# A change to a kernel

A Trainium2 kernel in Tile. Each change is traced through the code before it is run; then its result is given, and at the end why.

## The reference

~~~python
import jax, jax.numpy as jnp
from jax import lax
import numpy as np
D_MODEL = 1024
BATCH = 1
SEQ = 256
DEPTH = 2
D_POOL = D_MODEL // 2
POOL_WINDOWS = (2, 4, 8, 16)
N_POOL_GROUPS = len(POOL_WINDOWS)
POOL_GROUP = D_POOL // N_POOL_GROUPS
D_ATTN = D_MODEL // 2
HEAD_DIM = 64
N_HEADS = D_ATTN // HEAD_DIM
DILATED_PATTERNS = ((128, 1), (512, 4), (2048, 16))
Q_BLOCK = 128
D_IN = D_POOL + 3 * D_ATTN
D_FF = 2816
N_EXPERTS = 8
TOP_K = 2
D_FF_EXPERT = 3584
EPS = 1e-6
N_DENSE = (DEPTH + 1) // 2
N_MOE = DEPTH // 2
kernel_name = "hybrid_pool_dilated_attn_moe_block"
def rmsnorm(x, g):
    xf = x.astype(jnp.float32)
    y = xf * lax.rsqrt(jnp.mean(xf * xf, axis=-1, keepdims=True) + EPS)
    return (y * g.astype(jnp.float32)).astype(x.dtype)
def pool_mixer(u, w_pool, pool_scale):
    B, S, _ = u.shape
    uf = u.astype(jnp.float32)
    c = jnp.concatenate([jnp.zeros((B, 1, D_POOL), jnp.float32), jnp.cumsum(uf, axis=1)], axis=1)
    t = jnp.arange(S)
    diffs = []
    for gi, w in enumerate(POOL_WINDOWS):
        sl = slice(gi * POOL_GROUP, (gi + 1) * POOL_GROUP)
        cg = c[..., sl]
        lo = jnp.maximum(t + 1 - w, 0)
        win_sum = cg[:, 1:] - cg[:, lo]
        cnt = (t + 1 - lo).astype(jnp.float32)[None, :, None]
        diffs.append(win_sum / cnt - uf[..., sl])
    d = jnp.stack(diffs, axis=2).astype(u.dtype)
    z = jnp.einsum('bsgc,gce->bsge', d, w_pool).reshape(B, S, D_POOL)
    return rmsnorm(z, pool_scale)
def dilated_attention(q, k, v):
    B, H, S, Dh = q.shape
    nb = S // Q_BLOCK
    scale = HEAD_DIM ** -0.5
    qb = q.reshape(B, H, nb, Q_BLOCK, Dh).transpose(2, 0, 1, 3, 4)
    def block(args):
        bi, qblk = args
        pos = bi * Q_BLOCK + jnp.arange(Q_BLOCK)
        outs, lses = [], []
        for window, dil in DILATED_PATTERNS:
            n_keys = window // dil + 1
            kidx = pos[:, None] - dil * jnp.arange(n_keys)[None, :]
            valid = kidx >= 0
            kidx = jnp.maximum(kidx, 0)
            kg = k[:, :, kidx]
            vg = v[:, :, kidx]
            s = jnp.einsum('bhqd,bhqjd->bhqj', qblk, kg).astype(jnp.float32) * scale
            s = jnp.where(valid[None, None], s, -jnp.inf)
            m = jnp.max(s, axis=-1, keepdims=True)
            p = jnp.exp(s - m)
            den = jnp.sum(p, axis=-1, keepdims=True)
            o = jnp.einsum('bhqj,bhqjd->bhqd', p, vg.astype(jnp.float32)) / den
            outs.append(o)
            lses.append(m + jnp.log(den))
        wts = jax.nn.softmax(jnp.concatenate(lses, axis=-1), axis=-1)
        o = jnp.einsum('bhqp,pbhqd->bhqd', wts, jnp.stack(outs, axis=0))
        return o.astype(q.dtype)
    ob = lax.map(block, (jnp.arange(nb), qb))
    return ob.transpose(1, 2, 0, 3, 4).reshape(B, H, S, Dh)
def hybrid_mixer(h, w_in, w_pool, pool_scale, attn_gain, w_out):
    B, S, _ = h.shape
    proj = h @ w_in
    u = proj[..., :D_POOL]
    q, k, v = jnp.split(proj[..., D_POOL:], 3, axis=-1)
    to_heads = lambda t: t.reshape(B, S, N_HEADS, HEAD_DIM).transpose(0, 2, 1, 3)
    y_a = pool_mixer(u, w_pool, pool_scale)
    o = dilated_attention(to_heads(q), to_heads(k), to_heads(v))
    y_b = rmsnorm(o.transpose(0, 2, 1, 3).reshape(B, S, D_ATTN), attn_gain)
    return jnp.concatenate([y_a, y_b], axis=-1) @ w_out
def swiglu(h, wg, wu, wd):
    return (jax.nn.silu(h @ wg) * (h @ wu)) @ wd
def moe_swiglu(h, w_router, wg, wu, wd):
    B, S, D = h.shape
    xt = h.reshape(-1, D)
    logits = (xt @ w_router).astype(jnp.float32)
    top_v, top_i = lax.top_k(logits, TOP_K)
    gates = jax.nn.softmax(top_v, axis=-1)
    gate = jnp.sum(jax.nn.one_hot(top_i, N_EXPERTS, dtype=jnp.float32) * gates[..., None], axis=1)
    y = jnp.zeros_like(xt)
    for e in range(N_EXPERTS):
        y = y + gate[:, e:e + 1].astype(xt.dtype) * swiglu(xt, wg[e], wu[e], wd[e])
    return y.reshape(B, S, D)
def setup_inputs(seed: int = 0) -> dict:
    key = jax.random.key(seed)
    ks = jax.random.split(key, 20)
    f32 = jnp.float32
    nrm = lambda k, shape, fan_in: jax.random.normal(k, shape, f32) * (fan_in ** -0.5)
    gain = lambda k, shape: 1.0 + 0.05 * jax.random.normal(k, shape, f32)
    return {
        "x": jax.random.normal(ks[0], (BATCH, SEQ, D_MODEL), f32),
        "norm_mix": gain(ks[1], (DEPTH, D_MODEL)),
        "w_in": nrm(ks[2], (DEPTH, D_MODEL, D_IN), D_MODEL),
        "w_pool": nrm(ks[3], (DEPTH, N_POOL_GROUPS, POOL_GROUP, POOL_GROUP), POOL_GROUP),
        "pool_scale": gain(ks[4], (DEPTH, D_POOL)),
        "attn_gain": gain(ks[5], (DEPTH, D_ATTN)),
        "w_out": nrm(ks[6], (DEPTH, D_MODEL, D_MODEL), D_MODEL),
        "norm_ffn": gain(ks[7], (DEPTH, D_MODEL)),
        "ffn_wg": nrm(ks[8], (N_DENSE, D_MODEL, D_FF), D_MODEL),
        "ffn_wu": nrm(ks[9], (N_DENSE, D_MODEL, D_FF), D_MODEL),
        "ffn_wd": nrm(ks[10], (N_DENSE, D_FF, D_MODEL), D_FF),
        "w_router": nrm(ks[11], (N_MOE, D_MODEL, N_EXPERTS), D_MODEL),
        "moe_wg": nrm(ks[12], (N_MOE, N_EXPERTS, D_MODEL, D_FF_EXPERT), D_MODEL),
        "moe_wu": nrm(ks[13], (N_MOE, N_EXPERTS, D_MODEL, D_FF_EXPERT), D_MODEL),
        "moe_wd": nrm(ks[14], (N_MOE, N_EXPERTS, D_FF_EXPERT, D_MODEL), D_FF_EXPERT),
        "final_norm": gain(ks[15], (D_MODEL,)),
    }
def reference(x, norm_mix, w_in, w_pool, pool_scale, attn_gain, w_out, norm_ffn,
              ffn_wg, ffn_wu, ffn_wd, w_router, moe_wg, moe_wu, moe_wd, final_norm):
    for l in range(DEPTH):
        h = rmsnorm(x, norm_mix[l])
        x = x + hybrid_mixer(h, w_in[l], w_pool[l], pool_scale[l], attn_gain[l], w_out[l])
        h = rmsnorm(x, norm_ffn[l])
        if l % 2 == 0:
            i = l // 2
            x = x + swiglu(h, ffn_wg[i], ffn_wu[i], ffn_wd[i])
        else:
            i = l // 2
            x = x + moe_swiglu(h, w_router[i], moe_wg[i], moe_wu[i], moe_wd[i])
    return rmsnorm(x, final_norm)
_drawn_inputs = setup_inputs
def setup_inputs(seed=0):
    import zlib
    import numpy as np
    out = dict(_drawn_inputs(seed))
    spreads = {}
    factors = {}
    for name, (base, spread) in spreads.items():
        noise = np.random.default_rng([zlib.crc32(name.encode()), seed]).standard_normal(out[name].shape)
        drawn = base * np.exp(spread * noise) if base else spread * noise
        out[name] = __import__('jax').numpy.asarray(drawn.astype(out[name].dtype))
    for name, factor in factors.items():
        out[name] = (out[name] * factor).astype(out[name].dtype)
    return out
~~~

## The kernel

This version passes the check below. Parts that the changes do not touch are left out, as marked.

~~~python
from contextlib import ExitStack
import numpy as np
import concourse.bass as bass
import concourse.tile as tile
from concourse import mybir
from concourse.bass import ds
from concourse._compat import with_exitstack
F32 = mybir.dt.float32
F32R = mybir.dt.float32r
BF16 = mybir.dt.bfloat16
I32 = mybir.dt.int32
AF = mybir.ActivationFunctionType
ALU = mybir.AluOpType
AX = mybir.AxisListType
P = 128
SEQ = 256
NT = 2
D = 1024
NK = 8
DEPTH = 2
NH = 8
HD = 64
NG = 4
D_FF = 2816
NFU = D_FF // 256
NE = 8
D_FFE = 3584
NC_E = D_FFE // 512
EPS = 1e-6
NEG = -1e30
PIECE = 2048
VROW = NH * 65 + 64
PAD = 16
HALF = PIECE // 2
RAW_BUFS = 9
MORE_BUFS = 5
SPLIT_BUFS = 4
XG_BUFS = 8
G_MIX = 0
G_FFN = 16
G_POOL = 32
G_ATTN = 40
G_END = 48
C_ID = 0
C_GAIN = 128
C_CT = C_GAIN + G_END
C_BIAS = C_CT + 384
C_INV = C_BIAS + 384
C_TRI = C_INV + 64
C_TIE = C_TRI + 128
C_FIN = C_CT
C_IOTA = C_FIN + D
C_END = C_IOTA + 128
@with_exitstack
def hybrid_kernel(ctx: ExitStack, tc: tile.TileContext, x_d, cst_d, fin_d, router_d,
                  wpool_d, win_d, wout_d, ffn_d, moe_d, out_d):
    nc = tc.nc
    const = ctx.enter_context(tc.tile_pool(name="const", bufs=1))
    ring = ctx.enter_context(tc.tile_pool(name="ring", bufs=RAW_BUFS))
    small = ctx.enter_context(tc.tile_pool(name="small", bufs=2))
    work = ctx.enter_context(tc.tile_pool(name="work", bufs=2))
    ps = ctx.enter_context(tc.tile_pool(name="ps", bufs=2, space=bass.MemoryType.PSUM))
    xs = const.tile([P, NT, D], F32, name="xs")
    cst = const.tile([P, C_END], F32, name="cst")
    router = const.tile([P, NK, NE], F32, name="router")
# ... lines 66 to 69 left out
    ident = cst[:, C_ID:C_ID + P]
    junk = const.tile([P, 512], BF16, name="junk")
    half = const.tile([P, 1], F32, name="half")
# ... lines 73 to 76 left out
    def nm(s):
        uid[0] += 1
        return f"{s}_{uid[0]}"
    def bank(tag, bufs):
        return ps.tile([P, 512], F32, tag=tag, name=nm("ps" + tag), bufs=bufs)
    def bank_a():
        return bank("A", 4)
    def bank_s():
        return bank("S", 2)
    def bank_t():
        return bank("T", 2)
    more = []
    turn = [0]
    def raw_tile():
        i = turn[0]
        turn[0] += 1
        if more and i % (RAW_BUFS + MORE_BUFS) >= RAW_BUFS:
            return more[0].tile([P, PIECE], F32, tag="more", name=nm("raw"), bufs=MORE_BUFS)
        return ring.tile([P, PIECE], F32, tag="raw", name=nm("raw"), bufs=RAW_BUFS)
    class Split:
        def __init__(self, src, eng=None):
            raw = raw_tile()
            nc.sync.dma_start(raw, src)
            self.parts = []
            for i in range(2):
                hi = ring.tile([P, HALF], F32R, tag="hi", name=nm("hi"), bufs=SPLIT_BUFS)
                lo = ring.tile([P, HALF], F32R, tag="lo", name=nm("lo"), bufs=SPLIT_BUFS)
                part = raw[:, i * HALF:(i + 1) * HALF]
                nc.scalar.activation(hi, part, AF.Copy)
                (eng or nc.vector).tensor_tensor(lo, part, hi.bitcast(F32), op=ALU.subtract)
                self.parts.append((hi, lo))
        def at(self, c0, n):
            i, c = divmod(c0, HALF)
            return tuple(v[:, c:c + n] for v in self.parts[i])
    stage = Split
    def mm3(out, x, w, first, last, x_moves=False):
        for i, (a, b) in enumerate(((x[0], w[0]), (x[1], w[0]), (x[0], w[1]))):
            lhs, rhs = (b, a) if x_moves else (a, b)
            nc.tensor.matmul(out, lhs, rhs, start=first and i == 0, stop=last and i == 2)
    def sumsq(ss, i, src, n):
        nc.scalar.activation(junk, src, AF.Square, scale=n ** -0.5, accum_out=ss[:, i:i + 1])
    def rstd_to(out, ss, parts):
        mean = small.tile([P, 1], F32, tag="mean", name=nm("mean"), bufs=4)
        if parts == 2:
            nc.vector.tensor_scalar(mean, ss[:, 0:1], ss[:, 1:2], EPS, op0=ALU.add, op1=ALU.add)
        else:
            nc.vector.tensor_scalar(mean, ss[:, 0:1], EPS, None, op0=ALU.add)
        nc.gpsimd.tensor_tensor(out, mean, half, op=ALU.pow)
    def new_ss():
        return small.tile([P, 2], F32, tag="ss", name=nm("ss"), bufs=4)
    def split_evac(hi, lo, src, g):
        if g is None:
            nc.scalar.activation(hi, src, AF.Copy)
            nc.vector.tensor_tensor(lo, src, hi.bitcast(F32), op=ALU.subtract)
        else:
            nc.scalar.activation(hi, src, AF.Copy, scale=g)
            nc.vector.scalar_tensor_tensor(lo, src, g, hi.bitcast(F32), op0=ALU.mult, op1=ALU.subtract)
    def gain(base, k):
        return gains[:, base + k:base + k + 1]
    def turned(src, nk, hi, lo, k0, t, gbase):
        for kb in range(0, nk, 4):
            pt = bank_t()
            for k in range(4):
                nc.tensor.transpose(pt[:, k * P:(k + 1) * P], src[:, (kb + k) * P:(kb + k + 1) * P], ident)
            for k in range(4):
                split_evac(hi[:, k0 + kb + k, t * P:(t + 1) * P], lo[:, k0 + kb + k, t * P:(t + 1) * P],
                           pt[:, k * P:(k + 1) * P], gain(gbase, kb + k))
    class Norm:
        def __init__(self):
            self.r = small.tile([P, NT], F32, tag="r", name=nm("r"), bufs=2)
        def of(self, t):
            return self.r[:, t:t + 1]
        def add(self, t, acc, prev):
            for nb in range(2):
                v = xs[:, t, nb * 512:(nb + 1) * 512]
                if prev is None:
                    nc.vector.tensor_tensor(v, v, acc[nb, t], op=ALU.add)
                else:
                    nc.vector.scalar_tensor_tensor(v, acc[nb, t], prev.of(t), v, op0=ALU.mult, op1=ALU.add)
        def stats(self, t):
            ss = new_ss()
            for nb in range(2):
                sumsq(ss, nb, xs[:, t, nb * 512:(nb + 1) * 512], D)
            rstd_to(self.of(t), ss, 2)
        def spread(self, pool):
            bank = bank_t()
            one = pool.tile([P, P], F32, tag="one", name=nm("one"), bufs=1)
            nc.gpsimd.memset(one, 1.0)
            for t in range(NT):
                diag = pool.tile([P, P], F32, tag="diag", name=nm("diag"), bufs=2)
                nc.vector.tensor_scalar(diag, ident, self.of(t), None, op0=ALU.mult)
                nc.tensor.matmul(bank[:, t * P:(t + 1) * P], one, diag, start=True, stop=True)
            bc = pool.tile([P, SEQ], F32, tag="rbc", name=nm("rbc"), bufs=1)
            nc.vector.tensor_copy(bc, bank[:, 0:SEQ])
            return bc.unsqueeze(1).to_broadcast([P, 2, SEQ])
    def tok(hi, lo, k, t):
        return hi[:, k, t * P:(t + 1) * P], lo[:, k, t * P:(t + 1) * P]
    def hpair(pool):
        return (pool.tile([P, NK, SEQ], F32R, tag="hh", name=nm("hh"), bufs=2),
                pool.tile([P, NK, SEQ], F32R, tag="hl", name=nm("hl"), bufs=2))
    def mixer(l, pool, norm, hh, hl):
        wpool = pool.tile([P, NG, P], F32, tag="wpool", name=nm("wpool"), bufs=1)
        va = pool.tile([P, NT, VROW], F32, tag="va", name=nm("va"), bufs=1)
        nc.gpsimd.memset(va, 1.0)
        up = pool.tile([P, NG, PAD + SEQ], F32, tag="up", name=nm("up"), bufs=1)
        nc.gpsimd.memset(up[:, :, 0:PAD], 0.0)
        qT = pool.tile([P, 4, SEQ], F32, tag="qT", name=nm("qT"), bufs=1)
        kT = pool.tile([P, 4, SEQ], F32, tag="kT", name=nm("kT"), bufs=1)
        def proj_t(piece, evac):
            w = stage(win_d[l, piece])
            pb = bank_a()
            for cb in range(2):
                for k in range(NK):
                    mm3(pb[:, cb * 256:(cb + 1) * 256], (hh[:, k, :], hl[:, k, :]), w.at(k * 256 + cb * P, P),
                        k == 0, k == NK - 1, x_moves=True)
            evac(pb.rearrange("p (c t) -> p c t", c=2))
        def scores(h):
# ... lines 194 to 200 left out
            m = small.tile([P, 2], F32, tag="m", name=nm("m"), bufs=4)
            nc.vector.tensor_reduce(m[:, 0:1], sb[:, 0:128], axis=AX.X, op=ALU.max)
            nc.vector.tensor_reduce(m[:, 1:2], sb[:, 128:384], axis=AX.X, op=ALU.max)
            nm_ = small.tile([P, 2], F32, tag="nm", name=nm("nm"), bufs=4)
            nc.vector.tensor_tensor(nm_, m, negr, op=ALU.mult)
            p = pool.tile([P, 512], F32, tag="p", name=nm("p"), bufs=4)
# ... lines 207 to 222 left out
        identb = pool.tile([P, P], BF16, tag="identb", name=nm("identb"), bufs=1)
        nc.vector.tensor_copy(identb, ident)
        biasb = pool.tile([P, 384], BF16, tag="biasb", name=nm("biasb"), bufs=1)
        nc.vector.tensor_copy(biasb, cst[:, C_BIAS:C_BIAS + 384])
        negr = small.tile([P, NT], F32, tag="negr", name=nm("negr"), bufs=2)
# ... lines 228 to 235 left out
        y = [pool.tile([P, D], F32, tag="xn", name=nm("y"), bufs=2) for t in range(NT)]
        for h in range(NH):
# ... lines 238 to 241 left out
            pm = pool.tile([P, 384], F32, tag="pm", name=nm("pm"), bufs=2)
# ... lines 243 to 247 left out
            rd = small.tile([P, 2], F32, tag="rd", name=nm("rd"), bufs=4)
# ... lines 249 to 253 left out
        yh, yl = hpair(pool)
        dT = up[:, :, PAD:]
        def y_part(k0, t, src, gbase):
            part = y[t][:, k0 * P:k0 * P + 512]
            ss = new_ss()
            sumsq(ss, 0, src, 512)
            r = small.tile([P, 1], F32, tag="ry", name=nm("ry"), bufs=4)
            rstd_to(r, ss, 1)
            nc.vector.tensor_scalar(part, src, r, None, op0=ALU.mult)
            turned(part, 4, yh, yl, k0, t, gbase)
        for g2 in range(2):
# ... lines 265 to 267 left out
            for step in range(2 * g2 + 2):
# ... lines 269 to 271 left out
                nxt = pool.tile([P, 2, PAD + SEQ], F32, tag=f"win{step % 2}", name=nm("win"), bufs=1)
# ... lines 273 to 279 left out
                head = pool.tile([P, PAD], F32, tag="head", name=nm("head"), bufs=2)
# ... lines 281 to 288 left out
        def out_proj(kh, nb, t, w):
            for k in range(4):
                kk = 4 * kh + k
                mm3(acc[nb, t], tok(yh, yl, kk, t), w.at(k * 512, 512), kk == 4, kk == 3)
# ... lines 293 to 298 left out
        for nb in range(2):
# ... lines 300 to 304 left out
    def dense_ffn(l, i, pool, norm, hh, hl):
        acc = {(nb, t): bank_a() for t in range(NT) for nb in range(2)}
        def gated(a, ub):
            nc.vector.tensor_tensor(a, a, ub, op=ALU.mult)
            return a
        def a_tile(n):
            return work.tile([P, 512], F32, tag="a", name=nm("a"), bufs=2)[:, 0:n]
        def parted(a):
            ah = pool.tile([P, 512], F32R, tag="p", name=nm("ah"), bufs=4)
            al = pool.tile([P, 512], F32R, tag="p", name=nm("al"), bufs=4)
            split_evac(ah, al, a, None)
            return ah, al
# ... lines 317 to 332 left out
        def up_unit(j):
# ... lines 334 to 346 left out
            return parted(gated(a, banks[1]))
        def down_part(j, parts, w, t):
            for kk in range(2):
                c = kk * 256 + t * P
                for nb in range(2):
                    mm3(acc[nb, t], (parts[0][:, c:c + P], parts[1][:, c:c + P]), w.at(kk * D + nb * 512, 512),
                        j == 0 and kk == 0, j == NFU - 1 and kk == 1)
        prev = first_unit()
# ... lines 355 to 363 left out
        last = [(NFU - 2 + n, (prev, parts)[n], stage(ffn_d[i, NFU - 2 + n, 2])) for n in range(2)]
        return acc, lambda t: [down_part(j, p, w, t) for j, p, w in last]
    def handover(pool, gbase, acc=None, close=None, prev=None):
        norm = Norm()
        hh, hl = hpair(pool)
        for t in range(NT):
            if close is not None:
                close(t)
                norm.add(t, acc, prev)
            turned(xs[:, t, :], NK, hh, hl, 0, t, gbase)
            norm.stats(t)
        return norm, hh, hl
    def moe(l, pool, acc, close):
        hnh = pool.tile([P, NT, D], F32R, tag="hnh", name="hnh", bufs=1)
        hnl = pool.tile([P, NT, D], F32R, tag="hnl", name="hnl", bufs=1)
        logits = pool.tile([P, NT, NE], F32, tag="logits", name="logits", bufs=1)
        sel = pool.tile([P, NT, NE], BF16, tag="sel", name="sel", bufs=1)
        tie = cst[:, C_TIE:C_TIE + 64].rearrange("p (e j) -> p e j", j=NE)
        norm = Norm()
        grouter = pool.tile([P, NK, NE], F32, tag="grouter", name="grouter", bufs=1)
        nc.vector.tensor_tensor(grouter, router, gains[:, G_FFN + l * NK:G_FFN + (l + 1) * NK].unsqueeze(2)
                                .to_broadcast([P, NK, NE]), op=ALU.mult)
        trib = pool.tile([P, P], BF16, tag="trib", name="trib", bufs=1)
        nc.gpsimd.tensor_copy(trib, cst[:, C_TRI:C_TRI + P])
        oneb = pool.tile([P, P], BF16, tag="oneb", name="oneb", bufs=1)
        nc.gpsimd.memset(oneb, 1.0)
        def route(t):
            xn = xs[:, t, :]
            lb = bank_s()
            for kb in range(0, NK, 4):
# ... lines 394 to 396 left out
                hk = work.tile([P, 512], F32, tag="a", name=nm("hk"), bufs=2)
# ... lines 398 to 405 left out
            lt = pool.tile([NE, P], F32, tag="lt", name=nm("lt"), bufs=2)
# ... lines 407 to 413 left out
            gt = pool.tile(shape, F32, tag="gt", name=nm("gt"), bufs=2)
            eq = pool.tile(shape, F32, tag="eq", name=nm("eq"), bufs=2)
# ... lines 416 to 419 left out
            rank = pool.tile([P, NE], F32, tag="rank", name=nm("rank"), bufs=2)
# ... lines 421 to 423 left out
        for t in range(NT):
            close(t)
            norm.add(t, acc, None)
            route(t)
        cb = bank_s()
        nc.tensor.matmul(cb[:, 0:8], trib, sel[:, 0, :], start=True, stop=True)
        nc.tensor.matmul(cb[:, 8:16], oneb, sel[:, 0, :], start=True, stop=False)
        nc.tensor.matmul(cb[:, 8:16], trib, sel[:, 1, :], start=False, stop=True)
        slot = pool.tile([P, NT, NE], F32, tag="slot", name="slot", bufs=1)
        nc.vector.tensor_tensor(slot, sel, cb[:, 0:16].rearrange("p (t e) -> p t e", e=NE), op=ALU.mult)
        def dispatch(pm, ns):
            xg = []
            for k in range(NK):
                gb = bank_t()
                n = 0
                for part in (hnh, hnl):
                    for t in range(NT):
                        nc.tensor.matmul(gb[:, 0:ns * P], part[:, t, k * P:(k + 1) * P], pm[:, t, 0:ns * P],
                                         start=n == 0, stop=n == 3)
                        n += 1
                xh = pool.tile([P, 2 * P], F32R, tag="xh", name=nm("xh"), bufs=XG_BUFS)
                xl = pool.tile([P, 2 * P], F32R, tag="xl", name=nm("xl"), bufs=XG_BUFS)
                split_evac(xh[:, 0:ns * P], xl[:, 0:ns * P], gb[:, 0:ns * P], gain(G_FFN + l * NK, k))
                xg.append((xh, xl))
            rb = bank_t()
            for col in range(ns):
                for t in range(NT):
                    nc.tensor.matmul(rb[:, col:col + 1], pm[:, t, col * P:(col + 1) * P].bitcast(F32), norm.of(t),
                                     start=t == 0, stop=t == NT - 1)
            rslot = pool.tile([P, 2], F32, tag="rslot", name=nm("rslot"), bufs=2)
            nc.vector.tensor_copy(rslot[:, 0:ns], rb[:, 0:ns])
            return xg, rslot
        def slot_mask(pm, t, col, slot_col):
            nc.vector.tensor_scalar(pm[:, t, col * P:(col + 1) * P], cst[:, C_IOTA:C_IOTA + P],
                                    slot_col, None, op0=ALU.is_equal)
        def combine(y, pm, col, gate_col, last=False):
            tb = bank_t()
            for t in range(NT):
                nc.tensor.transpose(tb[:, t * P:(t + 1) * P], pm[:, t, col * P:(col + 1) * P].bitcast(F32), ident)
            pT = pool.tile([P, NT * P], F32R, tag="pT", name=nm("pT"), bufs=1)
            nc.vector.tensor_copy(pT, tb[:, 0:NT * P])
            for nb in range(2):
                if last and nb:
                    yh, yl = [work.tile([P, 512], F32R, tag="a", name=nm("y"), bufs=2) for i in range(2)]
                else:
                    yh = pool.tile([P, 512], F32R, tag="ah", name=nm("yh"), bufs=1)
                    yl = pool.tile([P, 512], F32R, tag="al", name=nm("yl"), bufs=1)
                split_evac(yh, yl, y[nb], None)
                for t in range(NT):
                    sb = bank_t()
                    nc.tensor.matmul(sb, pT[:, t * P:(t + 1) * P], yh, start=True, stop=False)
                    nc.tensor.matmul(sb, pT[:, t * P:(t + 1) * P], yl, start=False, stop=True)
                    xv = xs[:, t, nb * 512:(nb + 1) * 512]
                    nc.vector.scalar_tensor_tensor(xv, sb, gate_col(t), xv, op0=ALU.mult, op1=ALU.add)
                    if last and nb:
                        final_stats(t)
        def up_chunk(src, xg, col, eng=None):
            pb = bank_a()
            for i in range(2):
                w = stage(src(i), eng)
                for k in range(4):
                    x = tuple(v[:, col * P:(col + 1) * P] for v in xg[4 * i + k])
                    mm3(pb, x, w.at(k * 512, 512), i == 0 and k == 0, i == 1 and k == 3)
            return pb
        def act_chunk(gb, ub, r):
            a = work.tile([P, 512], F32, tag="a", name=nm("a"), bufs=2)
            nc.scalar.activation(a, gb, AF.Silu, scale=r)
            nc.vector.tensor_tensor(a, a, ub, op=ALU.mult)
            return a
        def turn_chunk(a):
            tb = bank_t()
            for j in range(4):
                nc.tensor.transpose(tb[:, j * P:(j + 1) * P], a[:, j * P:(j + 1) * P], ident)
            ah = pool.tile([P, 512], F32R, tag="ah", name=nm("ah"), bufs=1)
            al = pool.tile([P, 512], F32R, tag="al", name=nm("al"), bufs=1)
            split_evac(ah, al, tb, None)
            return ah, al
        def down_chunk(src, y, ah, al, first, last):
            for i in range(2):
                w = stage(src(4 + i))
                for kk in range(2):
                    j = 2 * i + kk
                    for nb in range(2):
                        mm3(y[nb], (ah[:, j * P:(j + 1) * P], al[:, j * P:(j + 1) * P]),
                            w.at(kk * D + nb * 512, 512), first and j == 0, last and j == 3)
        prev = None
        def flush():
            nonlocal prev
            if prev is None:
                return
            a, src, c, y, done = prev
            ah, al = turn_chunk(a)
            down_chunk(src, y, ah, al, c == 0, c == NC_E - 1)
            if done is not None:
                done()
            prev = None
        def expert(e_src, xg, rslot, col, done):
            nonlocal prev
            y = None
            for c in range(NC_E):
                src = lambda i, c=c: e_src(c, i)
                gb = up_chunk(src, xg, col, nc.gpsimd if prev is None else None)
                turned = None
                if prev is not None:
                    turned = turn_chunk(prev[0])
                ub = up_chunk(lambda i, s=src: s(2 + i), xg, col)
                a = act_chunk(gb, ub, rslot[:, col:col + 1])
                if prev is not None:
                    _, psrc, pc, py, pdone = prev
                    down_chunk(psrc, py, *turned, pc == 0, pc == NC_E - 1)
                    if pdone is not None:
                        pdone()
                if c == 0:
                    y = [bank_s() for nb in range(2)]
                prev = (a, src, c, y, (lambda y=y: done(y)) if c == NC_E - 1 else None)
        def open_pair(ep):
            pm = pool.tile([P, NT, 2 * P], F32R, tag="pm", name=nm("pm"), bufs=2)
            for t in range(NT):
                for col in range(2):
                    slot_mask(pm, t, col, slot[:, t, 2 * ep + col:2 * ep + col + 1])
            return pm, *dispatch(pm, 2)
        pair = open_pair(0)
        nb_ = bank_t()
        for t in range(NT):
            nc.tensor.matmul(nb_[:, 0:NE], oneb, sel[:, t, :], start=t == 0, stop=t == NT - 1)
        most = pool.tile([P, 1], F32, tag="most", name="most", bufs=1)
        nc.vector.tensor_reduce(most, nb_[:, 0:NE], axis=AX.X, op=ALU.max)
        most_i = pool.tile([P, 1], I32, tag="most_i", name="most_i", bufs=1)
        nc.vector.tensor_copy(most_i, most)
        counts = pool.tile([P, NE], F32, tag="counts", name="counts", bufs=1)
        nc.vector.tensor_copy(counts, nb_[:, 0:NE])
        gate = pool.tile([P, NT, NE], F32, tag="gate", name="gate", bufs=1)
        mx = pool.tile([P, NT], F32, tag="mx", name="mx", bufs=1)
        nc.vector.tensor_reduce(mx, logits, axis=AX.X, op=ALU.max)
        dif = pool.tile([P, NT, NE], F32, tag="dif", name="dif", bufs=1)
# ... lines 559 to 561 left out
        den = pool.tile([P, NT], F32, tag="den", name="den", bufs=1)
        nc.vector.tensor_reduce(den, dif, axis=AX.X, op=ALU.add)
        rden = pool.tile([P, NT], F32, tag="rden", name="rden", bufs=1)
        nc.vector.reciprocal(rden, den)
        nc.vector.tensor_tensor(rden, rden, norm.r, op=ALU.mult)
        nc.vector.tensor_tensor(gate, dif, rden.unsqueeze(2).to_broadcast([P, NT, NE]), op=ALU.mult)
        nc.gpsimd.dma_start(fin, fin_d.partition_broadcast(P))
        for ep in range(NE // 2):
            pm, xg, rslot = pair if ep == 0 else open_pair(ep)
            for col in range(2):
                e = 2 * ep + col
                expert(lambda c, i, e=e: moe_d[e, c, i], xg, rslot, col,
                       lambda y, pm=pm, col=col, e=e: combine(y, pm, col, lambda t: gate[:, t, e:e + 1],
                                                                  last=e == NE - 1))
        flush()
        n_most = nc.values_load(most_i[0:1, 0:1], min_val=0, max_val=SEQ,
                                skip_runtime_bounds_check_because="a count of the 256 tokens")
        with tc.If(n_most > P):
            with tc.For_i(0, NE) as e:
                cnt = small.tile([P, 1], I32, tag="cnt", name="cnt")
# ... lines 582 to 584 left out
                with tc.If(n_e > P):
                    sg_ = small.tile([P, 2, NT], F32, tag="slot_gate", name="slot_gate")
                    for t in range(NT):
                        nc.vector.tensor_scalar(sg_[:, 0, t:t + 1], slot[:, t, ds(e, 1)], float(P), None, op0=ALU.subtract)
                        nc.vector.tensor_copy(sg_[:, 1, t:t + 1], gate[:, t, ds(e, 1)])
                    pm = pool.tile([P, NT, 2 * P], F32R, tag="pm", name="pm_over", bufs=2)
                    for t in range(NT):
                        slot_mask(pm, t, 0, sg_[:, 0, t:t + 1])
                    xg, rslot = dispatch(pm, 1)
                    expert(lambda c, i: moe_d[ds(e, 1), c, i].rearrange("a p d -> p (a d)"), xg, rslot, 0,
                           lambda y: combine(y, pm, 0, lambda t: sg_[:, 1, t:t + 1]))
                    flush()
            for t in range(NT):
                final_stats(t)
    fin = cst[:, C_FIN:C_FIN + D]
    rfin = const.tile([P, NT], F32, name="rfin")
    def final_stats(t):
        ss = new_ss()
        for nb in range(2):
            sumsq(ss, nb, xs[:, t, nb * 512:(nb + 1) * 512], D)
        rstd_to(rfin[:, t:t + 1], ss, 2)
    with tc.tile_pool(name="dense", bufs=2) as pool:
# ... lines 607 to 612 left out
    with tc.tile_pool(name="moe", bufs=2, reuse_waits="tile") as pool, \
            tc.tile_pool(name="more", bufs=MORE_BUFS, reuse_waits="tile") as extra:
        more.append(extra)
        moe(1, pool, acc, close)
    with tc.tile_pool(name="fin", bufs=4) as pool:
        for t in range(NT):
            for nb in range(2):
                cols = slice(nb * 512, (nb + 1) * 512)
                o = pool.tile([P, 512], F32, tag="o", name=nm("o"))
# ... lines 622 to 624 left out
def _constants():
    c = np.zeros((P, C_END), np.float32)
    i = np.arange(P)
    c[:, C_ID:C_ID + P] = np.eye(P)
    def mult(q, k):
        d = q - k
        n = (d <= 128).astype(np.int64) + (d % 4 == 0) + (d % 16 == 0)
        return np.where(d >= 0, n, 0)
# ... lines 633 to 643 left out
def _by_k(w, k0, nk, c0, ncol):
    return w[k0 * P:(k0 + nk) * P, c0:c0 + ncol].reshape(nk, P, ncol).transpose(1, 0, 2).reshape(P, nk * ncol)
def _layout(a):
    f = {n: np.asarray(v) for n, v in a.items()}
    cols = lambda v: v.reshape(-1, P).T
# ... lines 649 to 672 left out
    cst = _constants()
# ... lines 674 to 686 left out
def kernel(**inputs):
# ... lines 688 to 691 left out
    for name, v in _layout(inputs).items():
        v = np.ascontiguousarray(v)
        arrays[f"in_{name}"] = v
        args.append(nc.dram_tensor(f"in_{name}", v.shape, mybir.dt.from_np(v.dtype), kind="ExternalInput").ap())
    args.append(nc.dram_tensor("out", (SEQ, D), F32, kind="ExternalOutput").ap())
# ... lines 697 to 701 left out
~~~

## The check

Each version is built for the chip and then run in the instruction-level simulator with its race detector on. The run must end, and the outputs must be finite and agree with the reference within bounds. A version can fail by a data race, a semaphore race, a deadlock, NaN or inf, wrong values, a read of memory that it has not written, or a refusal by the build. The simulator fills memory that was never written with NaN and refuses most reads of bytes that still belong to an earlier tile. Tile gives a tile its slot at its first write; tiles of one tag take their slots in the order in which the code first writes them, while other ready work may be reordered; a deadlock over slots is found when the kernel is built.

## Change 1, to the kernel above

~~~diff
--- before.py
+++ after.py
@@ -11,6 +11,7 @@
 I32 = mybir.dt.int32
 AF = mybir.ActivationFunctionType
 ALU = mybir.AluOpType
+EngineType = mybir.EngineType
 AX = mybir.AxisListType
 P = 128
 SEQ = 256
@@ -36,6 +37,7 @@
 MORE_BUFS = 5
 SPLIT_BUFS = 4
 XG_BUFS = 8
+LOOKAHEAD = 3
 G_MIX = 0
 G_FFN = 16
 G_POOL = 32
@@ -94,17 +96,20 @@
             return more[0].tile([P, PIECE], F32, tag="more", name=nm("raw"), bufs=MORE_BUFS)
         return ring.tile([P, PIECE], F32, tag="raw", name=nm("raw"), bufs=RAW_BUFS)
     class Split:
-        def __init__(self, src, eng=None):
-            raw = raw_tile()
-            nc.sync.dma_start(raw, src)
-            self.parts = []
-            for i in range(2):
-                hi = ring.tile([P, HALF], F32R, tag="hi", name=nm("hi"), bufs=SPLIT_BUFS)
-                lo = ring.tile([P, HALF], F32R, tag="lo", name=nm("lo"), bufs=SPLIT_BUFS)
-                part = raw[:, i * HALF:(i + 1) * HALF]
-                nc.scalar.activation(hi, part, AF.Copy)
-                (eng or nc.vector).tensor_tensor(lo, part, hi.bitcast(F32), op=ALU.subtract)
-                self.parts.append((hi, lo))
+        def __init__(self, src, whole=True):
+            self.raw = raw_tile()
+            nc.sync.dma_start(self.raw, src)
+            self.parts = [None, None]
+            if whole:
+                for i in range(2):
+                    self.part(i)
+        def part(self, i):
+            hi = ring.tile([P, HALF], F32R, tag="hi", name=nm("hi"), bufs=SPLIT_BUFS)
+            lo = ring.tile([P, HALF], F32R, tag="lo", name=nm("lo"), bufs=SPLIT_BUFS)
+            v = self.raw[:, i * HALF:(i + 1) * HALF]
+            nc.scalar.activation(hi, v, AF.Copy)
+            nc.vector.tensor_tensor(lo, v, hi.bitcast(F32), op=ALU.subtract)
+            self.parts[i] = (hi, lo)
         def at(self, c0, n):
             i, c = divmod(c0, HALF)
             return tuple(v[:, c:c + n] for v in self.parts[i])
@@ -431,118 +436,195 @@
         nc.tensor.matmul(cb[:, 8:16], trib, sel[:, 1, :], start=False, stop=True)
         slot = pool.tile([P, NT, NE], F32, tag="slot", name="slot", bufs=1)
         nc.vector.tensor_tensor(slot, sel, cb[:, 0:16].rearrange("p (t e) -> p t e", e=NE), op=ALU.mult)
-        def dispatch(pm, ns):
-            xg = []
-            for k in range(NK):
-                gb = bank_t()
-                n = 0
-                for part in (hnh, hnl):
+        def slot_mask(pm, t, col, slot_col):
+            return nc.vector.tensor_scalar(pm[:, t, col * P:(col + 1) * P], cst[:, C_IOTA:C_IOTA + P],
+                                           slot_col, None, op0=ALU.is_equal)
+        class Dispatch:
+            def __init__(self, pm, ns):
+                self.pm, self.n = pm, ns * P
+                self.xg = []
+                self.banks = {}
+                self.rslot = pool.tile([P, 2], F32, tag="rslot", name=nm("rslot"), bufs=2)
+            def gather(self, j):
+                bank = self.banks[j] = bank_a()
+                for i in range(2):
+                    k = 2 * j + i
+                    n = 0
+                    for part in (hnh, hnl):
+                        for t in range(NT):
+                            nc.tensor.matmul(bank[:, i * 256:i * 256 + self.n], part[:, t, k * P:(k + 1) * P],
+                                             self.pm[:, t, 0:self.n], start=n == 0, stop=n == 3)
+                            n += 1
+            def evac(self, j):
+                bank = self.banks.pop(j)
+                for i in range(2):
+                    xh = pool.tile([P, 2 * P], F32R, tag="xh", name=nm("xh"), bufs=XG_BUFS)
+                    xl = pool.tile([P, 2 * P], F32R, tag="xl", name=nm("xl"), bufs=XG_BUFS)
+                    split_evac(xh[:, 0:self.n], xl[:, 0:self.n], bank[:, i * 256:i * 256 + self.n],
+                               gain(G_FFN + l * NK, 2 * j + i))
+                    self.xg.append((xh, xl))
+            def gather_scale(self):
+                self.rb = bank_t()
+                for col in range(self.n // P):
                     for t in range(NT):
-                        nc.tensor.matmul(gb[:, 0:ns * P], part[:, t, k * P:(k + 1) * P], pm[:, t, 0:ns * P],
-                                         start=n == 0, stop=n == 3)
-                        n += 1
-                xh = pool.tile([P, 2 * P], F32R, tag="xh", name=nm("xh"), bufs=XG_BUFS)
-                xl = pool.tile([P, 2 * P], F32R, tag="xl", name=nm("xl"), bufs=XG_BUFS)
-                split_evac(xh[:, 0:ns * P], xl[:, 0:ns * P], gb[:, 0:ns * P], gain(G_FFN + l * NK, k))
-                xg.append((xh, xl))
-            rb = bank_t()
-            for col in range(ns):
+                        nc.tensor.matmul(self.rb[:, col:col + 1], self.pm[:, t, col * P:(col + 1) * P].bitcast(F32),
+                                         norm.of(t), start=t == 0, stop=t == NT - 1)
+            def evac_scale(self):
+                nc.vector.tensor_copy(self.rslot[:, 0:self.n // P], self.rb[:, 0:self.n // P])
+            def whole(self):
+                for j in range(NK // 2):
+                    self.gather(j)
+                    self.evac(j)
+                self.gather_scale()
+                self.evac_scale()
+                return self
+        class Job:
+            def __init__(self, src, dsp, col, gate_col, last=False):
+                self.src, self.dsp, self.col, self.gate_col, self.last = src, dsp, col, gate_col, last
+                self.y = None
+                self.banks = {}
+            def turn_mask(self):
+                self.tb = bank_t()
                 for t in range(NT):
-                    nc.tensor.matmul(rb[:, col:col + 1], pm[:, t, col * P:(col + 1) * P].bitcast(F32), norm.of(t),
-                                     start=t == 0, stop=t == NT - 1)
-            rslot = pool.tile([P, 2], F32, tag="rslot", name=nm("rslot"), bufs=2)
-            nc.vector.tensor_copy(rslot[:, 0:ns], rb[:, 0:ns])
-            return xg, rslot
-        def slot_mask(pm, t, col, slot_col):
-            nc.vector.tensor_scalar(pm[:, t, col * P:(col + 1) * P], cst[:, C_IOTA:C_IOTA + P],
-                                    slot_col, None, op0=ALU.is_equal)
-        def combine(y, pm, col, gate_col, last=False):
-            tb = bank_t()
-            for t in range(NT):
-                nc.tensor.transpose(tb[:, t * P:(t + 1) * P], pm[:, t, col * P:(col + 1) * P].bitcast(F32), ident)
-            pT = pool.tile([P, NT * P], F32R, tag="pT", name=nm("pT"), bufs=1)
-            nc.vector.tensor_copy(pT, tb[:, 0:NT * P])
-            for nb in range(2):
-                if last and nb:
+                    nc.tensor.transpose(self.tb[:, t * P:(t + 1) * P],
+                                        self.dsp.pm[:, t, self.col * P:(self.col + 1) * P].bitcast(F32), ident)
+            def evac_mask(self):
+                self.pT = pool.tile([P, NT * P], F32R, tag="pT", name=nm("pT"), bufs=1)
+                nc.scalar.activation(self.pT, self.tb[:, 0:NT * P], AF.Copy)
+            def evac_y(self, nb):
+                if self.last and nb:
                     yh, yl = [work.tile([P, 512], F32R, tag="a", name=nm("y"), bufs=2) for i in range(2)]
                 else:
                     yh = pool.tile([P, 512], F32R, tag="ah", name=nm("yh"), bufs=1)
                     yl = pool.tile([P, 512], F32R, tag="al", name=nm("yl"), bufs=1)
-                split_evac(yh, yl, y[nb], None)
+                split_evac(yh, yl, self.y[nb], None)
+                self.yh, self.yl = yh, yl
+            def scatter(self, nb):
                 for t in range(NT):
-                    sb = bank_t()
-                    nc.tensor.matmul(sb, pT[:, t * P:(t + 1) * P], yh, start=True, stop=False)
-                    nc.tensor.matmul(sb, pT[:, t * P:(t + 1) * P], yl, start=False, stop=True)
-                    xv = xs[:, t, nb * 512:(nb + 1) * 512]
-                    nc.vector.scalar_tensor_tensor(xv, sb, gate_col(t), xv, op0=ALU.mult, op1=ALU.add)
-                    if last and nb:
-                        final_stats(t)
-        def up_chunk(src, xg, col, eng=None):
-            pb = bank_a()
-            for i in range(2):
-                w = stage(src(i), eng)
-                for k in range(4):
-                    x = tuple(v[:, col * P:(col + 1) * P] for v in xg[4 * i + k])
-                    mm3(pb, x, w.at(k * 512, 512), i == 0 and k == 0, i == 1 and k == 3)
-            return pb
-        def act_chunk(gb, ub, r):
-            a = work.tile([P, 512], F32, tag="a", name=nm("a"), bufs=2)
-            nc.scalar.activation(a, gb, AF.Silu, scale=r)
-            nc.vector.tensor_tensor(a, a, ub, op=ALU.mult)
-            return a
-        def turn_chunk(a):
-            tb = bank_t()
-            for j in range(4):
-                nc.tensor.transpose(tb[:, j * P:(j + 1) * P], a[:, j * P:(j + 1) * P], ident)
-            ah = pool.tile([P, 512], F32R, tag="ah", name=nm("ah"), bufs=1)
-            al = pool.tile([P, 512], F32R, tag="al", name=nm("al"), bufs=1)
-            split_evac(ah, al, tb, None)
-            return ah, al
-        def down_chunk(src, y, ah, al, first, last):
-            for i in range(2):
-                w = stage(src(4 + i))
-                for kk in range(2):
-                    j = 2 * i + kk
-                    for nb in range(2):
-                        mm3(y[nb], (ah[:, j * P:(j + 1) * P], al[:, j * P:(j + 1) * P]),
-                            w.at(kk * D + nb * 512, 512), first and j == 0, last and j == 3)
-        prev = None
-        def flush():
-            nonlocal prev
-            if prev is None:
-                return
-            a, src, c, y, done = prev
-            ah, al = turn_chunk(a)
-            down_chunk(src, y, ah, al, c == 0, c == NC_E - 1)
-            if done is not None:
-                done()
-            prev = None
-        def expert(e_src, xg, rslot, col, done):
-            nonlocal prev
-            y = None
-            for c in range(NC_E):
-                src = lambda i, c=c: e_src(c, i)
-                gb = up_chunk(src, xg, col, nc.gpsimd if prev is None else None)
-                turned = None
-                if prev is not None:
-                    turned = turn_chunk(prev[0])
-                ub = up_chunk(lambda i, s=src: s(2 + i), xg, col)
-                a = act_chunk(gb, ub, rslot[:, col:col + 1])
-                if prev is not None:
-                    _, psrc, pc, py, pdone = prev
-                    down_chunk(psrc, py, *turned, pc == 0, pc == NC_E - 1)
-                    if pdone is not None:
-                        pdone()
-                if c == 0:
-                    y = [bank_s() for nb in range(2)]
-                prev = (a, src, c, y, (lambda y=y: done(y)) if c == NC_E - 1 else None)
-        def open_pair(ep):
-            pm = pool.tile([P, NT, 2 * P], F32R, tag="pm", name=nm("pm"), bufs=2)
-            for t in range(NT):
-                for col in range(2):
-                    slot_mask(pm, t, col, slot[:, t, 2 * ep + col:2 * ep + col + 1])
-            return pm, *dispatch(pm, 2)
-        pair = open_pair(0)
+                    b = bank_a()
+                    nc.tensor.matmul(b, self.pT[:, t * P:(t + 1) * P], self.yh, start=True, stop=False)
+                    nc.tensor.matmul(b, self.pT[:, t * P:(t + 1) * P], self.yl, start=False, stop=True)
+                    self.banks[nb, t] = b
+            def add(self, nb, t):
+                xv = xs[:, t, nb * 512:(nb + 1) * 512]
+                nc.vector.scalar_tensor_tensor(xv, self.banks.pop((nb, t)), self.gate_col(t), xv, op0=ALU.mult, op1=ALU.add)
+                if self.last and nb:
+                    final_stats(t)
+        class Chunk:
+            def __init__(self, job, c):
+                self.job, self.c = job, c
+            def silu(self):
+                self.a = work.tile([P, 512], F32, tag="a", name=nm("a"), bufs=2)
+                nc.scalar.activation(self.a, self.g, AF.Silu, scale=self.job.dsp.rslot[:, self.job.col:self.job.col + 1])
+            def gate_up(self):
+                nc.vector.tensor_tensor(self.a, self.a, self.u, op=ALU.mult)
+            def turn(self):
+                self.tb = bank_t()
+                for j in range(4):
+                    nc.tensor.transpose(self.tb[:, j * P:(j + 1) * P], self.a[:, j * P:(j + 1) * P], ident)
+            def evac(self):
+                self.ah = pool.tile([P, 512], F32R, tag="ah", name=nm("ah"), bufs=1)
+                self.al = pool.tile([P, 512], F32R, tag="al", name=nm("al"), bufs=1)
+                split_evac(self.ah, self.al, self.tb, None)
+            def up(self, kind, h, w):
+                if h == 0:
+                    setattr(self, kind, bank_a())
+                cols = slice(self.job.col * P, (self.job.col + 1) * P)
+                for i in range(2):
+                    k = 2 * h + i
+                    mm3(getattr(self, kind), tuple(v[:, cols] for v in self.job.dsp.xg[k]),
+                        tuple(v[:, i * 512:(i + 1) * 512] for v in w), k == 0, k == NK - 1)
+            def down(self, h, w):
+                if self.job.y is None:
+                    self.job.y = [bank_s() for nb in range(2)]
+                c = slice(h * P, (h + 1) * P)
+                for nb in range(2):
+                    mm3(self.job.y[nb], (self.ah[:, c], self.al[:, c]), tuple(v[:, nb * 512:(nb + 1) * 512] for v in w),
+                        self.c == 0 and h == 0, self.c == NC_E - 1 and h == 3)
+        def run(jobs, next_pair):
+            chunks = [Chunk(job, c) for job in jobs for c in range(NC_E)]
+            steps, base = [], []
+            for n in range(len(chunks) + 1):
+                base.append(len(steps))
+                if n < len(chunks):
+                    steps += [("g", n, h) for h in range(4)] + [("u", n, h) for h in range(4)]
+                if n:
+                    steps += [("d", n - 1, h) for h in range(4)]
+            end = len(steps)
+            before, after = {}, {}
+            def at(s, f, *a):
+                before.setdefault(s, []).append((f, a))
+            def then(s, f, *a):
+                after.setdefault(s, []).append((f, a))
+            for n, ch in enumerate(chunks):
+                b, nx, job = base[n], base[n + 1], ch.job
+                final = n == len(chunks) - 1
+                if ch.c == 3:
+                    then(b + 1, job.turn_mask)
+                    at(b + 2, job.evac_mask)
+                at(b + 4, ch.silu)
+                at(b + 8, ch.gate_up)
+                if final:
+                    then(b + 9, ch.turn)
+                    at(b + 10, ch.evac)
+                else:
+                    then(nx + 3, ch.turn)
+                    at(nx + 5, ch.evac)
+                if ch.c == NC_E - 1 and not final:
+                    e0 = base[n + 2]
+                    at(e0, job.evac_y, 0)
+                    then(e0 + 1, job.scatter, 0)
+                    at(e0 + 2, job.evac_y, 1)
+                    at(e0 + 3, job.add, 0, 0)
+                    at(e0 + 4, job.add, 0, 1)
+                    then(e0 + 3, job.scatter, 1)
+                    at(e0 + 6, job.add, 1, 0)
+                    at(e0 + 7, job.add, 1, 1)
+                    if job.col == 1:
+                        for i in range(4):
+                            at(b + i, next_pair, job, i)
+                        for j in range(4):
+                            then(b + 7 + j, lambda j=j, job=job: job.next.gather(j))
+                            at(b + 8 + j, lambda j=j, job=job: job.next.evac(j))
+                        then(b + 11, lambda job=job: job.next.gather_scale())
+                        at(b + 12, lambda job=job: job.next.evac_scale())
+            parts = {}
+            def split(s):
+                kind, n, h = steps[s]
+                if h % 2 == 0:
+                    i = {"g": 0, "u": 2, "d": 4}[kind] + h // 2
+                    parts[s] = parts[s + 1] = Split(chunks[n].job.src(chunks[n].c, i), whole=False)
+                parts[s].part(h % 2)
+            for s in range(LOOKAHEAD):
+                split(s)
+            for s in range(end):
+                if s + LOOKAHEAD < end:
+                    split(s + LOOKAHEAD)
+                for f, a in before.get(s, ()):
+                    f(*a)
+                kind, n, h = steps[s]
+                w = parts.pop(s).parts[h % 2]
+                if kind == "d":
+                    chunks[n].down(h, w)
+                else:
+                    chunks[n].up(kind, h, w)
+                for f, a in after.get(s, ()):
+                    f(*a)
+            job = jobs[-1]
+            for nb in range(2):
+                job.evac_y(nb)
+                job.scatter(nb)
+                for t in range(NT):
+                    job.add(nb, t)
+        def new_mask():
+            return pool.tile([P, NT, 2 * P], F32R, tag="pm", name=nm("pm"), bufs=2)
+        def mask_part(pm, ep, i):
+            t, col = divmod(i, 2)
+            return slot_mask(pm, t, col, slot[:, t, 2 * ep + col:2 * ep + col + 1])
+        pm0 = new_mask()
+        for i in range(4):
+            masked = mask_part(pm0, 0, i)
+        pair = Dispatch(pm0, 2).whole()
         nb_ = bank_t()
         for t in range(NT):
             nc.tensor.matmul(nb_[:, 0:NE], oneb, sel[:, t, :], start=t == 0, stop=t == NT - 1)
@@ -566,14 +648,18 @@
         nc.vector.tensor_tensor(rden, rden, norm.r, op=ALU.mult)
         nc.vector.tensor_tensor(gate, dif, rden.unsqueeze(2).to_broadcast([P, NT, NE]), op=ALU.mult)
         nc.gpsimd.dma_start(fin, fin_d.partition_broadcast(P))
-        for ep in range(NE // 2):
-            pm, xg, rslot = pair if ep == 0 else open_pair(ep)
-            for col in range(2):
-                e = 2 * ep + col
-                expert(lambda c, i, e=e: moe_d[e, c, i], xg, rslot, col,
-                       lambda y, pm=pm, col=col, e=e: combine(y, pm, col, lambda t: gate[:, t, e:e + 1],
-                                                                  last=e == NE - 1))
-        flush()
+        jobs = []
+        for e in range(NE):
+            jobs.append(Job(lambda c, i, e=e: moe_d[e, c, i], pair if e < 2 else None, e % 2,
+                            lambda t, e=e: gate[:, t, e:e + 1], last=e == NE - 1))
+        def next_pair(job, i):
+            ep = jobs.index(job) // 2 + 1
+            if i == 0:
+                job.next = Dispatch(new_mask(), 2)
+                jobs[2 * ep].dsp = jobs[2 * ep + 1].dsp = job.next
+            mask_part(job.next.pm, ep, i)
+        with tc.manual_schedule(engines={EngineType.PE, EngineType.DVE, EngineType.Activation}):
+            run(jobs, next_pair)
         n_most = nc.values_load(most_i[0:1, 0:1], min_val=0, max_val=SEQ,
                                 skip_runtime_bounds_check_because="a count of the 256 tokens")
         with tc.If(n_most > P):
@@ -590,10 +676,9 @@
                     pm = pool.tile([P, NT, 2 * P], F32R, tag="pm", name="pm_over", bufs=2)
                     for t in range(NT):
                         slot_mask(pm, t, 0, sg_[:, 0, t:t + 1])
-                    xg, rslot = dispatch(pm, 1)
-                    expert(lambda c, i: moe_d[ds(e, 1), c, i].rearrange("a p d -> p (a d)"), xg, rslot, 0,
-                           lambda y: combine(y, pm, 0, lambda t: sg_[:, 1, t:t + 1]))
-                    flush()
+                    over = Dispatch(pm, 1).whole()
+                    run([Job(lambda c, i: moe_d[ds(e, 1), c, i].rearrange("a p d -> p (a d)"), over, 0,
+                             lambda t: sg_[:, 1, t:t + 1])], None)
             for t in range(NT):
                 final_stats(t)
     fin = cst[:, C_FIN:C_FIN + D]
~~~

### Trace

1. The diff, in order.
 - Adds `EngineType` and `LOOKAHEAD = 3`.
 - `Split` gains `whole` and `part(i)`, on tags raw/more, hi and lo (4 each). The `eng` argument goes.
 - `dispatch` becomes `Dispatch`: two k blocks per A bank, xh/xl (8 each), rslot (2), rb in T.
 - `combine` becomes `Job`: pT (1), y in S (2), ah/al (1), scatter in A (4).
 - The expert chunk helpers become `Chunk`: `a` (2), one T bank, g and u in A.
 - `run` is a step table with callbacks. It is called under `tc.manual_schedule` on PE, DVE and Activation, and again in the overflow branch without it.

2. Step table. `base` is 0, 8, 20, 32, and so on. Chunk 0 has g0-3 and u0-3. Each later block has g, u, then d of the previous chunk (12 steps). The last block, `base[56]`, is d of chunk 55 only. For n >= 1, `b + 12` is `nx`; for n = 0, `b + 8` is `nx`. The only uses of `b + 9` and above are for the final chunk and for a c = 6 chunk, so n >= 1 holds there.

3. Are the weight slices the same? Piece `h // 2`, half `h % 2` holds 1024 columns. For g/u, `k = 2 * h + i` uses columns i*512: h=3 gives piece 1, half 1, k=6 and 7, formerly `w.at(1024)` and `w.at(1536)` with `xg[6]`, `xg[7]`. For d, h=3 is piece 5, half 1, j=3, columns nb*512, formerly `w.at(D + nb*512)`. These agree. The start flag is k == 0 for g/u and c == 0, h == 0 for y; the stop flag is k == 7, and h == 3 of c = 6. `parts[s + 1]` is set together with `parts[s]`, so an odd step finds its Split.

4. Is hi/lo depth 4 enough? Steps 0, 1, 2 are split first; at s=0, step 3 is split: four tiles. At s=1 step 4 needs the slot of step 0, whose matmuls were written at s=0. At s=100, step 103 needs that of 99, already written. At the end no further splits occur. Raw tiles are read at two consecutive splits, well inside 9+5 slots.

5. Ordinary chunk n. `silu` at b+4 reads g after its eighth k block at b+3. `gate_up` at b+8 reads u after b+7. `turn` follows nx+3, `evac` is at nx+5, and d runs at nx+8 to nx+11. The next `silu` at nx+4 takes the other `a` slot. The next regular `evac` comes at nx+17, after d is done. Chunk 0: gate_up at 8, turn after 11, evac at 13, d at 16-19. Each read follows its write.

6. Final chunk, n = 55. `then(b + 9, ch.turn)`, `at(b + 10, ch.evac)`. The ah/al tags have one buffer, and d of chunk 54 reads the old ah at b+8 to b+11. Question: does the new ah, written in the code before the old one's last two reads, lock up? ACT's write must wait for PE at b+10 and b+11. Those matmuls need the weights of b+10 and b+11, split at steps b+7 and b+8, which precede this evac on ACT and DVE. They also need the old ah (b+5) and the S banks. The transpose after b+9 needs only gate_up at b+8. The split of b+13, before the evac on ACT, needs the slot of b+9, already freed on PE. So PE reaches b+11 without the evac, frees ah, and ACT continues. DVE's al write waits the same way. There is no cycle provided `manual_schedule` keeps order per named engine, which its argument indicates. A single global order would make this a build deadlock; the printed lines do not show such an order.
 Data is safe, because chunk 54 holds its own tile object and slot reuse waits for its readers.

7. Combine of a job ending at chunk n, with e0 = base[n+2]. Its y stops at e0-1. `evac_y(0)` at e0 takes ah after the old d reads; scatter 0 follows e0+1; `evac_y(1)` at e0+2; scatter 1 follows e0+3; the next chunk's evac is at e0+5. The new y first appears at e0+8, after both y reads, so two S banks suffice. pT is written at c = 3 and read in the next job's c = 1, before that job's own c = 3.

8. A banks here. At e0+1: g, s00, s01. `add(0, 0)` at e0+3 frees s00; then s10, s11 join: g, s01, s10, s11, exactly four. At e0+4 add(0,1) and silu free two before u is allocated. Were the fifth tile to follow g's slot instead, its wait would be on silu, whose operand PE finished at e0+3 and whose ACT predecessors need only earlier PE work. No cycle either way.

9. Next pair, n = 6 + 14m + 7. Masks are written at b to b+3 in the second pm slot; the older occupant was last read in its pair's mask transposes and gathers. Gathers follow b+7 to b+10, evacs are at b+8 to b+11. The last use of old xg is u h=3 at b+7, so the eight xh slots are free at evac 0; all eight new ones exist at b+12 when g begins. The scale bank is gathered after b+11 and copied at b+12, before silu at b+16. `jobs[2 * ep].dsp` is set at b, before any lookup by those jobs. ep runs 1, 2, 3; job 7 is excluded by `not final`.

10. Two groups share one gather bank. The Trainium skill on PSUM says `first_mm` clears bits across the bank but not data. Group i=0 has received all four products before i=1 starts, so its columns 0-255 stay intact; 2*256 fp32 fill exactly 2 KiB. The evac waits on both.

11. T banks: mask transpose after b+1, copied b+2; chunk transpose b+3 to b+5; scale bank b+11 to b+12; final transpose b+9 to b+10. Never more than two. The ACT Copy of pT from PSUM into SBUF is legal, and its 0/1 values are exact in F32R.

12. Tail. After the last d, evac_y(0) waits for ah, scatter and adds follow; nb=1 takes the two `a` slots, chunk 55's being free since its transpose. `final_stats` runs per t after both halves of xs are added.

13. Overflow: one job, seven chunks, final at n=6. ns=1 gives 128 columns at i*256, and only those are read, by column 0. The Job reads `sg_` and pm of that iteration. The mapping is unchanged, and ah is again the tight tag; there too d of chunk 5 does not need the final evac.

14. Split's other callers in partly omitted `first_unit`, `up_unit` and `mixer` are not all visible. The printed ones pass one argument, and `whole=True` splits both halves as before.

15. Weighing. No missing write, wrong index or unsatisfiable wait was found. The riskiest access is the final chunk's ah written at b+10 under one buffer; `split(s + LOOKAHEAD)` closes it, having already supplied b+10 and b+11. The remaining doubt is how the builder treats the manual order. A pass is forecast.

Verdict before the run: it passes the check (chance of passing: 80 in 100).

### Result

The version passed the check.

## Why change 1 passed

A near version gave wrong values:

~~~text
output 0 (1, 256, 1024): relative error 1.548e-01 (under 2e-2 is asked for); farthest at (0, 153, 407): -1.002498984336853 for 0.4486728608608246
~~~

From that version to this one:

~~~diff
--- before.py
+++ after.py
@@ -483,4 +483,5 @@
                 self.src, self.dsp, self.col, self.gate_col, self.last = src, dsp, col, gate_col, last
                 self.y = None
+                self.banks = {}
             def turn_mask(self):
                 self.tb = bank_t()
@@ -500,13 +501,12 @@
                 self.yh, self.yl = yh, yl
             def scatter(self, nb):
-                self.banks = []
                 for t in range(NT):
                     b = bank_a()
                     nc.tensor.matmul(b, self.pT[:, t * P:(t + 1) * P], self.yh, start=True, stop=False)
                     nc.tensor.matmul(b, self.pT[:, t * P:(t + 1) * P], self.yl, start=False, stop=True)
-                    self.banks.append(b)
+                    self.banks[nb, t] = b
             def add(self, nb, t):
                 xv = xs[:, t, nb * 512:(nb + 1) * 512]
-                nc.vector.scalar_tensor_tensor(xv, self.banks[t], self.gate_col(t), xv, op0=ALU.mult, op1=ALU.add)
+                nc.vector.scalar_tensor_tensor(xv, self.banks.pop((nb, t)), self.gate_col(t), xv, op0=ALU.mult, op1=ALU.add)
                 if self.last and nb:
                     final_stats(t)
~~~

The easiest break is that one job's two scatters overlap. `scatter(0)` is written after e0+1, and `add(0, 0)` comes at e0+3. `scatter(1)` comes after that step, and `add(0, 1)` only at e0+4. Two sets of banks are therefore alive under one name. `self.banks[nb, t] = b`, with `self.banks.pop((nb, t))` in `add`, keeps them apart.

The near version ran `self.banks = []` in every scatter and read `self.banks[t]`. At e0+4, `add(0, 1)` took the bank of nb = 1, t = 1 and added it to columns 0-511 of tokens 128-255. The right bank was never added. This hits seven of the eight jobs, because the last job's tail adds right after each scatter. The message's farthest point, token 153 and column 407, lies in exactly that block, though the message names no line.

No race or NaN arises, since the bank read is written and ordered. The rule comes from the code: a Python attribute is looked up when the callback runs. The kernel before the change was protected by its local `sb`, consumed immediately after its matmuls.

On a chip. No chip run of this version is shown, and a pass in the simulator leaves that open.

The trace in hindsight. The forecast was right. Steps 7 and 8 decided it for this risk: they place `scatter(1)` before `add(0, 1)` and count "g, s01, s10, s11, exactly four". They treat s01 as still reachable but never quote the `[nb, t]` key that makes it so, and step 15 names the final ah write as the riskiest access instead. Step 6 rested on a guess about `manual_schedule` keeping order per named engine; the pass settles that the final `evac` causes no build deadlock. Step 14 rested on partly left-out callers, which the pass also settles.

To carry over. When a change spreads one object's work over a step table of callbacks, list for each attribute its assignments and reads in step order, and check that no second assignment falls before the last read of the first value.
